# A change to a kernel

A Trainium2 kernel in raw Bass. Each change is traced through the code before it is run; then its result is given, and at the end why.

## The inputs

From the reference program:

~~~python
D_MODEL = 2048
BATCH = 1
SEQ = 256
DEPTH = 2
HEAD_DIM = 128
GRID_W = 64
BLOCK = 128
EPS = 1e-6
A_HEADS = 8
NA_ROWS = 8
NA_COLS = 16
B_Q_HEADS = 8
B_KV_HEADS = 2
AXIAL_THETA = 10000.0
C_Q_HEADS = 12
C_KV_HEADS = 4
C_WINDOW = 128
C_SIDE_BLOCKS = -(-C_WINDOW // BLOCK)
D_DILATIONS = ((128, 1), (512, 4), (2048, 16))
D_GROUPS = len(D_DILATIONS)
D_SLOTS = 4
D_Q_HEADS = D_GROUPS * D_SLOTS
ROPE_THETA = 500000.0
ROPE_DIMS = HEAD_DIM // 4
FFN_HIDDEN = ((-(-8 * D_MODEL // 3)) + 255) // 256 * 256
N_EVEN = (DEPTH + 1) // 2
N_ODD = DEPTH // 2
AB_IN = (3 * A_HEADS + B_Q_HEADS + 2 * B_KV_HEADS) * HEAD_DIM
AB_OUT = (A_HEADS + B_Q_HEADS) * HEAD_DIM
CD_IN = (C_Q_HEADS + 2 * C_KV_HEADS + D_Q_HEADS + 2 * D_SLOTS) * HEAD_DIM
CD_OUT = (C_Q_HEADS + D_SLOTS) * HEAD_DIM
kernel_name = "hybrid_natten_axial_window_dilated_encoder"
_drawn_inputs = setup_inputs
def setup_inputs(seed: int = 0) -> dict:
    key = jax.random.key(seed)
    ks = jax.random.split(key, 20)
    nrm = lambda k, shape, sc: jax.random.normal(k, shape, jnp.float32) * sc
    gain = lambda k, shape: 1.0 + 0.05 * jax.random.normal(k, shape, jnp.float32)
    return {
        "x": nrm(ks[0], (BATCH, SEQ, D_MODEL), 1.0),
        "attn_norm": gain(ks[1], (DEPTH, D_MODEL)),
        "ffn_norm": gain(ks[2], (DEPTH, D_MODEL)),
        "ab_w_in": nrm(ks[3], (N_EVEN, D_MODEL, AB_IN), D_MODEL ** -0.5),
        "ab_w_out": nrm(ks[4], (N_EVEN, AB_OUT, D_MODEL), AB_OUT ** -0.5),
        "a_q_norm": gain(ks[5], (N_EVEN, HEAD_DIM)),
        "a_k_norm": gain(ks[6], (N_EVEN, HEAD_DIM)),
        "a_rpb": nrm(ks[7], (N_EVEN, A_HEADS, 2 * NA_ROWS - 1, 2 * NA_COLS - 1), 0.5),
        "b_q_norm": gain(ks[8], (N_EVEN, HEAD_DIM)),
        "b_k_norm": gain(ks[9], (N_EVEN, HEAD_DIM)),
        "cd_w_in": nrm(ks[10], (N_ODD, D_MODEL, CD_IN), D_MODEL ** -0.5),
        "cd_w_out": nrm(ks[11], (N_ODD, CD_OUT, D_MODEL), CD_OUT ** -0.5),
        "c_q_norm": gain(ks[12], (N_ODD, HEAD_DIM)),
        "c_k_norm": gain(ks[13], (N_ODD, HEAD_DIM)),
        "c_sink": nrm(ks[14], (N_ODD, C_Q_HEADS), 0.5),
        "d_q_norm": gain(ks[15], (N_ODD, HEAD_DIM)),
        "d_k_norm": gain(ks[16], (N_ODD, HEAD_DIM)),
        "w_gate": nrm(ks[17], (DEPTH, D_MODEL, FFN_HIDDEN), D_MODEL ** -0.5),
        "w_up": nrm(ks[18], (DEPTH, D_MODEL, FFN_HIDDEN), D_MODEL ** -0.5),
        "w_down": nrm(ks[19], (DEPTH, FFN_HIDDEN, D_MODEL), FFN_HIDDEN ** -0.5),
    }
def setup_inputs(seed=0):
    import zlib
    import numpy as np
    out = dict(_drawn_inputs(seed))
    spreads = {}
    factors = {'attn_norm': 2.739,
     'a_q_norm': 5.45,
     'a_k_norm': 6.192,
     'b_q_norm': 8.0,
     'b_k_norm': 8.0,
     'c_q_norm': 8.0,
     'c_k_norm': 8.0,
     'c_sink': 8.0,
     'd_q_norm': 8.0,
     'd_k_norm': 8.0}
    for name, (base, spread) in spreads.items():
        noise = np.random.default_rng([zlib.crc32(name.encode()), seed]).standard_normal(out[name].shape)
        drawn = base * np.exp(spread * noise) if base else spread * noise
        out[name] = __import__('jax').numpy.asarray(drawn.astype(out[name].dtype))
    for name, factor in factors.items():
        out[name] = (out[name] * factor).astype(out[name].dtype)
    return out
~~~

## The kernel

This version passes the check below. Parts that the changes do not touch are left out, as marked.

~~~python
from contextlib import ExitStack
import concourse.bass as bass
from concourse import mybir
F32 = mybir.dt.float32
F32R = mybir.dt.float32r
BF16 = mybir.dt.bfloat16
ALU = mybir.AluOpType
ACT = mybir.ActivationFunctionType
AX = mybir.AxisListType
P = 128
SEQ = 256
TOK = SEQ // P
D_MODEL = 2048
FFN = 5632
DH = 128
N = 512
KC = D_MODEL // P
HC = FFN // P
XT = D_MODEL // N
HT = FFN // N
EPS = 1e-6
SCALE = DH ** -0.5
LOWEST = -2.0 ** 127
RING = 4
LEAD = RING - 1
UC = 2
KU = KC // UC
# ... lines 28 to 33 stand in the diff
            (0, "q_c", 0), (1, "q_c", 4), (2, "q_c", 8), (9, "v_d", 0)]
AB_MOVED = 12
AB_ITEMS = ([("b", h, 26 + 3 * h, None, 36 + 3 * h) for h in range(8)]
            + [("a", h, t, None, t + 10) for h, t in enumerate((50, 53, 56, 59))]
            + [("a", h, t, t + 4, t + 6) for h, t in zip(range(4, 8), (72, 73, 74, 75))])
# ... lines 39 to 49 left out
class Mixer:
    def __init__(self, layer, tiles, items, chunks, fills, heads_before, qk_before, finished_before, last_users):
# ... lines 52 to 75 left out
        last = dict(last_users)
# ... lines 77 to 103 left out
        for p, (_, k, h0) in enumerate(self.tiles):
# ... lines 105 to 107 left out
def plan():
    ph, u, a, b, f, th = {}, 0, 0, 0, 0, 2 * XT
# ... lines 110 to 112 left out
    for layer, (tiles, items, chunks) in enumerate(((AB_TILES, AB_ITEMS, AB_CHUNKS), (CD_TILES, CD_ITEMS, CD_CHUNKS))):
# ... lines 114 to 116 left out
        u, a, f = u + KU * len(tiles), a + len(tiles), m.fills
        heads, qk, finished = heads + len(items), qk + len(m.qk_tiles), finished + len(m.finish_rank)
        last_users = m.last_users
        ph["out", layer] = dict(u=u, a=a, b=b, f=f, th=th)
        u, a, b, th = u + KU * XT, a + XT - 1, b + 1, th + 2 * XT
# ... lines 122 to 128 stand in the diff
class Steps:
    def __init__(self, eng, sem):
        self.eng, self.sem, self.n = eng, sem, 0
    def then(self, ins):
        self.n += 1
        ins.then_inc(self.sem, 1)
        self.eng.wait_ge(self.sem, self.n)
def encoder(nc, x, attn_gain, ffn_gain, ab_w_in, ab_w_out, a_gain, a_bias, b_gain, cd_w_in, cd_w_out,
            cd_gain, cd_gain_rot, sink, w_gate, w_up, w_down, ident, ident16, masks, axial, partial, out):
    ph, mixers, n_units = plan()
    with ExitStack() as ctx:
        def sb(name, shape, dt=F32, c=ctx):
            return c.enter_context(nc.sbuf_tensor(name, shape, dt))
        def sem(name):
            return ctx.enter_context(nc.semaphore(name))
        psum = ctx.enter_context(nc.psum_tensor("psum", [P, 8, N], F32))
        ACC = [psum[:, 0:2, :], psum[:, 2:4, :]]
        SCORES = 2
# ... lines 147 to 163 left out
        minus_half = sb("minus_half", [P, TOK * 4])
        rowmax = sb("rowmax", [P, 4, TOK])
        negmax = sb("negmax", [P, 4, TOK])
        denom = sb("denom", [P, 4, TOK])
        sinkexp = sb("sinkexp", [P, 4, TOK])
# ... lines 169 to 176 stand in the diff
        stage = [sb(f"stage{k}", [P, TOK, N]) for k in range(4)]
        probs = sb("probs", [P, 3, TOK, SEQ])
        turn_sb = sb("turn_sb", [P, 4, SEQ])
        land_sb = sb("land_sb", [P, 4, TOK, 4, 32])
        with ExitStack() as ab:
# ... lines 182 to 213 left out
        ht_hi = sb("ht_hi", [P, HC, SEQ], F32R)
        ht_lo = sb("ht_lo", [P, HC, SEQ], F32R)
# ... lines 216 to 229 left out
        w_loaded = [sem(f"w_loaded{s}") for s in range(RING)]
        hi_ready = sem("hi_ready")
        lo_ready = sem("lo_ready")
        unit_used = sem("unit_used")
        acc_done = [sem("acc0_done"), sem("acc1_done")]
        acc_free = [sem("acc0_free"), sem("acc1_free")]
# ... lines 236 to 239 left out
        tile_split = sem("tile_split")
        x_stored = sem("x_stored")
        ssq_done = sem("ssq_done")
# ... lines 243 to 261 left out
        negmax_ready = sem("negmax_ready")
        exp_done = sem("exp_done")
        probs_ready = sem("probs_ready")
        o_full = sem("o_full")
        ot_hi_ready = sem("ot_hi_ready")
        ot_ready = sem("ot_ready")
# ... lines 268 to 273 stand in the diff
            for f in fills:
                eng.wait_ge(t_read[f % 2], f // 2 + 1)
        def o_bank():
            return psum[:, OBANK, 0:SEQ]
        def heads_of(s, n):
            return s[:, :, 0:n * DH].rearrange("p t (h d) -> p t h d", d=DH)
# ... lines 280 to 322 left out
        def wait_residual(eng, layer, name, n):
            pair, use = residual_use(layer, name, n)
# ... lines 325 to 329 left out
        def split_count(layer, name, half):
            return ph[name, layer]["th"] - 2 * XT + half + 1
        RES = {("out", 0): 0, ("down", 0): XT, ("out", 1): 2 * XT, ("down", 1): 3 * XT}
        LN_OF = {("out", 0): 1, ("down", 0): 2, ("out", 1): 3}
# ... lines 334 to 341 left out
        def _(sp):
            def load(u, slot, src, c0, n, cols, first=False):
                if not first:
                    sp.wait_ge(lo_ready, u - RING + 1)
                rows = src[c0 * P:(c0 + n) * P, cols].rearrange("(c p) n -> p c n", p=P)
                sp.dma_start(w_raw[:, slot, 0:n, :], rows).then_inc(w_loaded[slot], 16)
# ... lines 348 to 352 left out
            def load_input(h):
                cols = slice(h * UC * P, (h + 1) * UC * P)
# ... lines 355 to 385 left out
            def move_probs(v):
                m = mixers[0]
                for n in range(AB_MOVED):
                    slot, use = n % 2, n // 2
# ... lines 390 to 430 left out
            for layer in range(2):
# ... lines 432 to 454 left out
                for i, (n, k) in enumerate(OUT_UNITS):
                    move_blocks(layer, KU * len(m.tiles) + i)
                    if layer == 0:
                        move_probs(KU * len(m.tiles) + i)
                    load(ph["out", layer]["u"] + i, i % RING, w_out[layer], m.chunks[UC * k], UC,
                         slice(n * N, n * N + N))
                with sp.Fori(0, HT) as i:
                    for half, w in enumerate((w_gate[layer], w_up[layer])):
# ... lines 463 to 468 stand in the diff
        @block.tensor
        def _(pe):
            def unit(u, slot, hi, lo, chunks, pair, use, first, last):
                if isinstance(u, int) and u == 0:
                    for c, chunk in enumerate(chunks):
                        pe.wait_ge(*((half_lo, 1) if c == 0 else (lo_ready, 1)))
                        for tok in range(TOK):
                            ts = slice(tok * P, tok * P + P)
                            acc = ACC[pair][:, tok, :]
                            nc.tensor.matmul(acc, hi[:, chunk, ts], w_hi[:, slot, c, :], start=c == 0, stop=False)
                            nc.tensor.matmul(acc, hi[:, chunk, ts], w_lo[:, slot, c, :], start=False, stop=False)
                            mm = nc.tensor.matmul(acc, lo[:, chunk, ts], w_hi[:, slot, c, :], start=False, stop=False)
                    mm.then_inc(unit_used, 1)
                    return
                pe.wait_ge(lo_ready, u + 1)
                for tok in range(TOK):
                    if first:
                        pe.wait_ge(acc_free[pair], use * TOK + (tok + 1 - TOK)) if use_positive(use, tok) else None
                    ts = slice(tok * P, tok * P + P)
                    for c, chunk in enumerate(chunks):
                        acc = ACC[pair][:, tok, :]
# ... lines 490 to 492 left out
                        mm = nc.tensor.matmul(acc, lo[:, chunk, ts], w_hi[:, slot, c, :], start=False, stop=end)
                    if last and tok == 0:
                        mm.then_inc(acc_done[pair], 1)
# ... lines 496 to 501 left out
            def transposes(src, bank):
                for c in range(2):
                    for tok in range(TOK):
                        mm = nc.tensor.transpose(t_bank(bank)[:, c, tok * P:tok * P + P], src(c, tok), ident_sb[:])
                mm.then_inc(t_full, 1)
            def attention(layer, t):
                m = mixers[layer]
                for n, (kind, h, _, at, _) in enumerate(m.items):
                    if t == at:
# ... lines 511 to 513 left out
                        slot = 0 if kind == "d" else n % 3
                        transposes(lambda kt, qt: probs[:, slot, qt, kt * P:kt * P + P], 0)
                for n in m.pv:
                    kind, h, _, _, at = m.items[n]
                    if t == at:
# ... lines 519 to 534 left out
                        for kt in range(TOK):
                            pt = landed_probs(layer, n, kt) if m.moved(n) else pt_of(layer, n)[:, kt, :]
                            mm = nc.tensor.matmul(o_bank(), vt[:, kt, vh * DH:vh * DH + DH], pt,
                                                  start=kt == 0, stop=kt == TOK - 1)
                        mm.then_inc(o_full, 1)
                for n, (kind, h, at, *_) in enumerate(m.items):
                    if t == at:
# ... lines 542 to 547 left out
                        for tok in range(TOK):
                            b = m.banks[n][0]
                            dst = psum[:, SCORES + b, tok * SEQ:tok * SEQ + SEQ]
                            mm = nc.tensor.matmul(dst, query(kind, h, tok), keys(kind, kh), start=True, stop=True)
                        if kind == "d":
                            for par in range(2):
                                for g in range(1, 3):
                                    b, at0 = m.banks[n][1], par * SEQ + (g - 1) * P
                                    mm = nc.tensor.matmul(psum[:, SCORES + b, at0:at0 + P], query(kind, 4 * g + h, par),
# ... lines 557 to 572 left out
            for layer in range(2):
                m, pi, po, pu, pd = mixers[layer], *(ph[s, layer] for s in ("in", "out", "up", "down"))
                for p in range(len(m.tiles)):
                    for k in range(KU):
                        t = KU * p + k
                        if p == 0:
                            if layer == 0:
                                wait_read(pe, k)
                            else:
                                pe.wait_ge(tile_split, split_count(0, "down", k))
# ... lines 583 to 586 left out
                for i, (n, k) in enumerate(OUT_UNITS):
# ... lines 588 to 591 left out
                    pair, use = residual_use(layer, "out", n)
# ... lines 593 to 595 left out
                def up_tile(i, first):
                    for half in range(2):
                        for k in range(KU):
                            if first and half == 0:
                                pe.wait_ge(tile_split, split_count(layer, "out", k))
                            unit(i * (2 * KU) + (pu["u"] + half * KU + k), k % RING, xt_hi, xt_lo, (2 * k, 2 * k + 1),
                                 half, i + (pu["a"] if half == 0 else pu["b"]), k == 0, k == KU - 1)
# ... lines 603 to 608 stand in the diff
                            pe.wait_ge(tile_split, split_count(layer, "up", (c0 + nch - 1) // 2))
                        unit(n * DU + (pd["u"] + k), k % RING, ht_hi, ht_lo, range(c0, c0 + nch), 0, n + pd["a"],
                             k == 0, k == DU - 1)
                down_tile(0, True)
                with pe.Fori(0, XT - 1) as j:
                    down_tile(j + 1, False)
        @block.scalar
        def _(act):
            def split(u, slot, n=UC, ring_full=True):
                act.wait_ge(w_loaded[slot], loads(u, slot))
                if ring_full:
                    act.wait_ge(unit_used, u - RING + 1)
                nc.scalar.activation(w_hi[:, slot, 0:n, :], w_raw[:, slot, 0:n, :], ACT.Copy).then_inc(hi_ready, 1)
            def loads(u, slot):
                if isinstance(u, int):
                    return 16 * (u // RING + 1)
                return u * (16 // RING) + 16 - (16 // RING) * slot
            def tok_done(pair, tok, uses, units):
                if tok == 0:
                    act.wait_ge(acc_done[pair], uses)
                else:
                    act.wait_ge(unit_used, units)
# ... lines 631 to 640 left out
            def residual_ssq(layer, name, n):
                wait_residual(act, layer, name, n)
                act.wait_ge(ssq_done, n + XT * LN_OF[name, layer])
# ... lines 644 to 646 left out
                ins.then_inc(ssq_done, 1)
            def residual_hi(layer, name, n):
# ... lines 649 to 653 left out
                for half in range(2):
                    for c in range(2 * half, 2 * half + 2):
                        if moved(name, n):
                            dst = xt_hi[:, n * 4 + c, :].rearrange("p (t a i) -> p t a i", t=TOK, a=4)
                            src = landed_chunk(c)
                        else:
                            dst, src = chunk_of(xt_hi, n * 4, c), turn_sb[:, c, :]
                        ins = nc.scalar.activation(dst, src, ACT.Copy, scale=gain_of(gain, n * 4, c))
                    ins.then_inc(t_hi, 1)
# ... lines 663 to 670 stand in the diff
                    tok_done(0, tok, i + (pu["a"] + 1), i * (2 * KU) + (pu["u"] + KU))
                    ins = nc.scalar.activation(stage[0][:, tok, :], ACC[0][:, tok, :], ACT.Silu,
                                               scale=rstd[:, 2 * layer + 1, tok:tok + 1])
                    ins.then_inc(acc_free[0], 1)
            def hidden_hi(layer, i):
                act.wait_ge(turned, turn_count(layer, "up", i))
                for half in range(2):
                    nc.scalar.activation(ht_hi[:, bass.ds(i * 4 + 2 * half, 2), :], turn_sb[:, 2 * half:2 * half + 2, :],
                                         ACT.Copy).then_inc(t_hi, 1)
            def evacuate(layer, p):
                m, pi = mixers[layer], ph["in", layer]
                _, kind, h0 = m.tiles[p]
                if p == 0 and layer:
                    act.wait_ge(rstd_ready, 2 * layer + 1)
                    act.wait_ge(x_stored, RES["out", layer] + 1)
# ... lines 686 to 688 left out
                for tok in range(TOK):
                    tok_done(0, tok, pi["a"] + p + 1, pi["u"] + KU * (p + 1))
                    scale = rstd[:, 2 * layer, tok:tok + 1]
                    acc = ACC[0][:, tok, :]
                    if kind == "kv_b":
                        nc.scalar.activation(v_b[:, tok, :], acc[:, 2 * DH:], ACT.Copy)
                        nc.scalar.activation(raw[:, tok, 0:2 * DH], acc[:, 0:2 * DH], ACT.Copy).then_inc(acc_free[0], 1)
# ... lines 696 to 710 left out
            def attention(layer, t):
                m = mixers[layer]
                for n in m.pv:
                    kind, h, _, _, at = m.items[n]
# ... lines 715 to 719 left out
                for q, p in enumerate(m.qk_tiles):
                    _, kind, h0 = m.tiles[p]
                    cols = 2 * DH if kind == "kv_b" else N
# ... lines 723 to 801 left out
            for layer in range(2):
                m, pi, po, pu, pd = mixers[layer], *(ph[s, layer] for s in ("in", "out", "up", "down"))
                for p in range(len(m.tiles)):
                    for k in range(KU):
# ... lines 806 to 833 left out
                        if layer == 1 and p == 4 and k == 1:
                            act.wait_ge(masks_loaded, MASKS)
                            for par in range(2):
                                for g in range(2):
                                    nc.scalar.activation(mask_d[:, par, 1, g * P:g * P + P],
                                                         dilated_masks()[:, g, par, par::2],
                                                         ACT.Copy).then_inc(masks_ready, 1)
# ... lines 841 to 851 left out
                def up_tile(i, first):
                    for half in range(2):
                        for k in range(KU):
                            if half == 1 and k == LEAD:
                                if first:
                                    act.wait_ge(rstd_ready, 2 * layer + 2)
                                    act.wait_ge(x_stored, RES["down", layer] + 1)
                                silu(layer, i)
                            split(i * (2 * KU) + (pu["u"] + half * KU + k), k % RING)
                            if first and half == 0 and k == LEAD + 2:
                                residual_ssq(layer, "out", XT - 1)
                            if first and half == 0 and k == LEAD + 3:
                                residual_hi(layer, "out", XT - 1)
                            if not first and half == 0 and k == LEAD + 3:
                                hidden_hi(layer, i - 1)
# ... lines 867 to 889 stand in the diff
            step = Steps(dve, dve_step)
            nc.vector.memset(stage[3][:, 0, :], 0.0).then_inc(warm_ready, 1)
            def split(u, slot, n=UC):
                dve.wait_ge(hi_ready, u + 1)
                nc.vector.tensor_tensor(w_lo[:, slot, 0:n, :], w_raw[:, slot, 0:n, :],
                                        w_hi[:, slot, 0:n, :].bitcast(F32), ALU.subtract).then_inc(lo_ready, 1)
            def tok_done(pair, tok, uses, units):
                if tok == 0:
                    dve.wait_ge(acc_done[pair], uses)
                else:
                    dve.wait_ge(unit_used, units)
            def fill_to_xt(hi_count, bank, chunk, gain, gain_col):
                dve.wait_ge(t_hi, hi_count)
                for c in range(2):
                    hi = xt_hi[:, bass.ds(chunk + c, 1), :].rearrange("p c t -> p (c t)")
                    lo = xt_lo[:, bass.ds(chunk + c, 1), :].rearrange("p c t -> p (c t)")
                    ins = nc.vector.scalar_tensor_tensor(out=lo, in0=t_bank(bank)[:, c, :],
                                                         scalar=gain_x[:, gain, bass.ds(gain_col + c, 1)],
# ... lines 908 to 919 stand in the diff
                for tok in range(TOK):
                    tok_done(pair, tok, use + 1, residual_units(layer, name, n))
                    ins = nc.vector.tensor_tensor(stage[0][:, tok, :], ACC[pair][:, tok, :],
                                                  x_res[:, tok, bass.ds(n * N, N)], ALU.add)
                    ins.then_inc(acc_free[pair], 1)
            def turn(layer, name, n, q):
                if q == 0:
                    dve.wait_ge(t_hi, n * 2 + ph[name, layer]["th"])
                    if name == "up":
                        dve.wait_ge(acc_free[1], n * 2 + (2 * ph[name, layer]["b"] + 2))
                    else:
                        wait_residual(dve, layer, name, n)
                    if name == "out":
                        dve.wait_ge(blocks_out, 16 * (mixers[layer].move0 + len(mixers[layer].qk_tiles) + 2))
                src = stage[1 if name == "up" else 0][:].rearrange("p t (c r j) -> p r c t j", c=4, r=4)
                dst = turn_sb[:].rearrange("p c (t q i) -> p q c t i", t=TOK, q=4)
                for r in range(4):
                    ins = nc.vector.transpose(dst[32 * r:32 * r + 32, q], src[32 * q:32 * q + 32, r])
                if q == 3:
                    ins.then_inc(turned, 1)
# ... lines 940 to 943 left out
            def residual_lo(layer, name, n):
# ... lines 945 to 949 left out
                for half in range(2):
                    dve.wait_ge(t_hi, n * 2 + (ph[name, layer]["th"] + half + 1))
                    for c in range(2 * half, 2 * half + 2):
# ... lines 953 to 958 left out
                        for part, src, high in parts:
                            ins = nc.vector.scalar_tensor_tensor(out=part, in0=src,
# ... lines 961 to 966 left out
            def hidden(layer, i):
                pu = ph["up", layer]
                dve.wait_ge(acc_free[0], i * 2 + (2 * pu["a"] + 2))
                for tok in range(TOK):
                    tok_done(1, tok, i + (pu["b"] + 1), (i + 1) * (2 * KU) + pu["u"])
                    ins = nc.vector.scalar_tensor_tensor(out=stage[1][:, tok, :], in0=ACC[1][:, tok, :],
                                                         scalar=rstd[:, 2 * layer + 1, tok:tok + 1],
                                                         in1=stage[0][:, tok, :], op0=ALU.mult, op1=ALU.mult)
                    ins.then_inc(acc_free[1], 1)
            def hidden_lo(layer, i):
                dve.wait_ge(turned, turn_count(layer, "up", i))
                for half in range(2):
                    dve.wait_ge(t_hi, i * 2 + (ph["up", layer]["th"] + half + 1))
                    cs = bass.ds(i * 4 + 2 * half, 2)
                    ins = nc.vector.tensor_tensor(ht_lo[:, cs, :], turn_sb[:, 2 * half:2 * half + 2, :],
                                                  ht_hi[:, cs, :].bitcast(F32), ALU.subtract)
                    ins.then_inc(tile_split, 1)
            def rotate_axial(which, n0, n1, n2):
# ... lines 985 to 987 left out
                for tok in range(TOK):
                    for s in range(2):
                        pair = "p h (a s j) -> p h a s j"
# ... lines 991 to 993 left out
                        ins = nc.vector.tensor_tensor(dst, src, sin.unsqueeze(1).broadcast_to([P, nh, 2, DH // 4]),
# ... lines 995 to 997 left out
            def rotate_partial(which, dst, n1, n0, n2):
                cos = partial_sb[:, which, 0].unsqueeze(2).broadcast_to([P, TOK, 4, 32])
                nc.vector.tensor_tensor(n1, n2, cos, ALU.mult)
                for s in range(2):
                    sin = partial_sb[:, which, 1, :, 16 * s:16 * s + 16].unsqueeze(2).broadcast_to([P, TOK, 4, 16])
                    ins = nc.vector.tensor_tensor(n0[:, :, :, 16 * s:16 * s + 16], n2[:, :, :, 16 - 16 * s:32 - 16 * s],
# ... lines 1004 to 1087 left out
            def attention(layer, t):
# ... lines 1089 to 1098 left out
                for q, p in enumerate(m.qk_tiles):
                    _, kind, h0 = m.tiles[p]
# ... lines 1101 to 1103 left out
                for n, (kind, h, at, *_) in enumerate(m.items):
                    s = n % 4
                    if t == at + 1:
# ... lines 1107 to 1110 left out
                        if kind == "a":
                            dve.wait_ge(bias_loaded[h % 2], 16 * (h // 2 + 1))
                            b = m.banks[n][0]
                            for tok in range(TOK):
                                src = psum[:, SCORES + b, tok * SEQ:tok * SEQ + SEQ]
                                ins = nc.vector.scalar_tensor_tensor(out=logit_sb[:, n % 2, tok], in0=src,
# ... lines 1117 to 1124 left out
                        if kind in "cd":
# ... lines 1126 to 1130 left out
                            for tok in range(TOK):
                                cols = slice(tok * SEQ, tok * SEQ + SEQ)
# ... lines 1133 to 1148 left out
                        else:
                            ins = nc.vector.scalar_tensor_tensor(out=negmax[:, s], in0=rowmax[:, s], scalar=-1.0, in1=sr,
# ... lines 1151 to 1155 left out
                    if t == m.exp_tick(n) + 1:
# ... lines 1157 to 1159 left out
                        if kind == "d":
                            step.then(nc.vector.tensor_tensor(probs[:, 1, :, 0:P], probs[:, 1, :, 0:P],
                                                              probs[:, 1, :, P:SEQ], ALU.add))
                            for par in range(2):
                                ins = nc.vector.tensor_tensor(probs[:, 0, par, par::2], probs[:, 0, par, par::2],
# ... lines 1165 to 1167 left out
                        slot = 0 if kind == "d" else n % 3
# ... lines 1169 to 1177 left out
                        elif m.moved(n):
                            dve.wait_ge(probs_ready, m.head0 + n + 1)
                            if n >= 2:
                                dve.wait_ge(probs_out[n % 2], 16 * (n // 2))
                            dst = turned_probs(n % 2).rearrange("p (b g i) -> p g b i", b=4, g=TOK * 2)
                            blocked = probs[:, slot].rearrange("p t (c b j) -> p (t c) b j", c=2, b=4)
# ... lines 1184 to 1189 stand in the diff
                    for k in range(KU):
                        if layer == 1 and p == 0 and k == LEAD - 1:
                            residual_add(0, "down", XT - 1)
                        if layer == 0 and p == 0 and k == 0:
                            input_lo(0)
                        if layer == 0 and p == 0 and k == 0:
                            dve.wait_ge(half_hi, 1)
                            nc.vector.tensor_tensor(w_lo[:, 0, 0, :], w_raw[:, 0, 0, :], w_hi[:, 0, 0, :].bitcast(F32),
                                                    ALU.subtract).then_inc(half_lo, 1)
                            input_lo(1)
                            dve.wait_ge(hi_ready, 1)
                            nc.vector.tensor_tensor(w_lo[:, 0, 1, :], w_raw[:, 0, 1, :], w_hi[:, 0, 1, :].bitcast(F32),
                                                    ALU.subtract).then_inc(lo_ready, 1)
# ... lines 1203 to 1264 left out
                def down_tile(n, first):
                    for k, (_, nch) in enumerate(DOWN_UNITS):
                        if k == LEAD - 1:
                            if first:
                                hidden(layer, HT - 1)
                            else:
                                residual_add(layer, "down", n - 1)
                        split(n * DU + (pd["u"] + k), k % RING, nch)
# ... lines 1273 to 1289 stand in the diff
            step.then(nc.gpsimd.memset(minus_half[:], -0.5))
            nc.gpsimd.sem_inc(x_stored, 1)
            nc.gpsimd.sem_inc(stored, 16 * TOK)
            def norm_rstd(ln):
                pool.wait_ge(msq_ready, ln + 1)
                step.then(nc.gpsimd.tensor_scalar(msq_eps[:], msq[:], 1.0 / D_MODEL, EPS, ALU.mult, ALU.add))
# ... lines 1296 to 1309 left out
            def keep_residual(layer, name):
                if name == "out":
                    for n in range(XT):
                        wait_residual(pool, layer, name, n)
                        nc.gpsimd.tensor_copy(x_res[:, :, n * N:n * N + N], stage[0][:]).then_inc(x_stored, 1)
# ... lines 1315 to 1327 left out
def rope_tables(pos, dims, theta):
    import numpy as np
    half = dims // 2
# ... lines 1331 to 1334 left out
def kernel(**inputs):
# ... lines 1336 to 1340 left out
    cols, rows_n, kr, win = 64, SEQ // 64, min(8, SEQ // 64), 16
# ... lines 1342 to 1364 left out
    pair = np.stack([by_partition(pc), by_partition(psn)], 1)
# ... lines 1366 to 1395 left out
~~~

## The check

Each version is built for the chip and then run in the instruction-level simulator with its race detector on. The run must end, and the outputs must be finite and agree with the reference within bounds. A version can fail by a data race, a semaphore race, a deadlock, NaN or inf, wrong values, a read of memory that it has not written, or a refusal by the build. The simulator fills memory that was never written with NaN and refuses most reads of bytes that still belong to an earlier tile.

## Change 1, to the kernel above

~~~diff
--- before.py
+++ after.py
@@ -28,6 +28,15 @@
 DOWN_UNITS = [(k, 2) for k in range(0, 20, 2)] + [(k, 1) for k in range(20, 24)] + [(k, 2) for k in range(24, HC, 2)]
 DU = len(DOWN_UNITS)
 assert DU % RING == 0 and KU % RING == 0 and sum(n for _, n in DOWN_UNITS) == HC
+PAIRS = HC // 2
+SEVEN = (3, 6, 9, 12, 15, 18)
+PLAIN_END = 19
+TWIN_UNITS = [(j, p) for p in range(PLAIN_END) for j in range(2)]
+TWIN_UNITS += [(j, p) for j in range(2) for p in range(PLAIN_END, PAIRS)]
+TU = len(TWIN_UNITS)
+TWIN_END = [max(i for i, (tile, _) in enumerate(TWIN_UNITS) if tile == j) for j in range(2)]
+SEVEN_END = 2 * SEVEN[-1] + 1
+assert TU % RING == 0 and SEVEN_END + LEAD < TWIN_END[0] + LEAD
 AB_TILES = [(8, "kv_b", 0), (6, "q_b", 0), (7, "q_b", 4), (0, "q_a", 0), (2, "k_a", 0), (4, "v_a", 0),
             (1, "q_a", 4), (3, "k_a", 4), (5, "v_a", 4)]
 CD_TILES = [(8, "k_d", 0), (5, "q_d", 0), (6, "q_d", 4), (7, "q_d", 8), (3, "k_c", 0), (4, "v_c", 0),
@@ -122,7 +131,7 @@
         ph["up", layer] = dict(u=u, a=a, b=b, f=f, th=th)
         u, a, b, th = u + 2 * KU * HT, a + HT, b + HT, th + 2 * HT
         ph["down", layer] = dict(u=u, a=a, b=b, f=f, th=th)
-        u, a = u + DU * XT, a + XT
+        u, a = u + (DU * XT if layer == 0 else TU * XT // 2), a + XT
         if layer == 0:
             th += 2 * XT
     return ph, mixers, u
@@ -169,8 +178,16 @@
         rdenom = sb("rdenom", [P, 4, TOK])
         sb("front_pad", [P, 96])
         x_res = sb("x_res", [P, TOK, D_MODEL])
-        xt_hi = sb("xt_hi", [P, KC, SEQ], F32R)
-        xt_lo = sb("xt_lo", [P, KC, SEQ], F32R)
+        with ExitStack() as norm:
+            xt_hi = sb("xt_hi", [P, KC, SEQ], F32R, c=norm)
+            xt_lo = sb("xt_lo", [P, KC, SEQ], F32R, c=norm)
+        t_raw = sb("t_raw", [P, 4, N])
+        t_hi_sb = sb("t_hi_sb", [P, 4, N], F32R)
+        t_lo_sb = sb("t_lo_sb", [P, 4, N], F32R)
+        s_raw = sb("s_raw", [P, 4, P])
+        a_raw = sb("a_raw", [P, UC, SEQ])
+        s_hi = sb("s_hi", [P, 4, P], F32R)
+        s_lo = sb("s_lo", [P, 4, P], F32R)
         w_raw = sb("w_raw", [P, RING, UC, N])
         w_hi = sb("w_hi", [P, RING, UC, N], F32R)
         w_lo = sb("w_lo", [P, RING, UC, N], F32R)
@@ -268,6 +285,24 @@
         dve_step = sem("dve_step")
         pool_step = sem("pool_step")
         stored = sem("stored")
+        s_summed = sem("s_summed")
+        s_hi_ready = sem("s_hi_ready")
+        s_ready = sem("s_ready")
+        t13_summed = sem("t13_summed")
+        t24_summed = sem("t24_summed")
+        th_ready = sem("th_ready")
+        tl_ready = sem("tl_ready")
+        seven_used = sem("seven_used")
+        p1_copied = sem("p1_copied")
+        combined = sem("combined")
+        x_combined = sem("x_combined")
+        added = sem("added")
+        def plain_bank(d, j, tok):
+            return psum[:, (4 if d == 0 else 0) + 2 * j + tok, :]
+        def seven_bank(d, which):
+            return psum[:, (0 if d == 0 else 4) + which, :]
+        def twin_unit(d, i):
+            return ph["down", 1]["u"] + TU * d + i
         def t_bank(f):
             return psum[:, TBANK + f % 2, :].rearrange("p (c t) -> p c t", c=2)
         def wait_read(eng, *fills):
@@ -463,6 +498,12 @@
                         for k in range(KU):
                             load(i * (2 * KU) + (ph["up", layer]["u"] + half * KU + k), k % RING, w, UC * k, UC,
                                  bass.ds(i * N, N))
+                if layer == 1:
+                    for d in range(XT // 2):
+                        for i, (j, p) in enumerate(TWIN_UNITS):
+                            n = 2 * d + j
+                            load(twin_unit(d, i), i % RING, w_down[1], UC * p, UC, slice(n * N, n * N + N))
+                    continue
                 with sp.Fori(0, XT) as n:
                     for k, (c0, nc_) in enumerate(DOWN_UNITS):
                         load(n * DU + (ph["down", layer]["u"] + k), k % RING, w_down[layer], c0, nc_, bass.ds(n * N, N))
@@ -603,6 +644,57 @@
                 up_tile(0, True)
                 with pe.Fori(0, HT - 1) as j:
                     up_tile(j + 1, False)
+                def three(acc, a_hi, a_lo, b_hi, b_lo, start, stop=False):
+                    nc.tensor.matmul(acc, a_hi, b_hi, start=start, stop=False)
+                    nc.tensor.matmul(acc, a_hi, b_lo, start=False, stop=False)
+                    return nc.tensor.matmul(acc, a_lo, b_hi, start=False, stop=stop)
+                def own(acc, p, c, tok, b_hi, b_lo, start, stop=False):
+                    ts = slice(tok * P, tok * P + P)
+                    return three(acc, ht_hi[:, UC * p + c, ts], ht_lo[:, UC * p + c, ts], b_hi, b_lo, start, stop)
+                def seven_products(d, i, p):
+                    s = len(SEVEN) * d + SEVEN.index(p)
+                    first, last = p == SEVEN[0], p == SEVEN[-1]
+                    a, b = i % RING, (i + 1) % RING
+                    if first:
+                        if d == 0:
+                            pe.wait_ge(acc_free[1], TOK * ph["down", 1]["b"])
+                            pe.wait_ge(acc_free[0], TOK * ph["down", 1]["a"])
+                        else:
+                            pe.wait_ge(added, TOK * 2)
+                    pe.wait_ge(lo_ready, twin_unit(d, i) + 1)
+                    own(seven_bank(d, 0), p, 0, 0, w_hi[:, a, 0, :], w_lo[:, a, 0, :], first, last)
+                    mm = own(plain_bank(d, 0, 0), p, 1, 0, w_hi[:, a, 1, :], w_lo[:, a, 1, :], False)
+                    mm.then_inc(unit_used, 1)
+                    pe.wait_ge(lo_ready, twin_unit(d, i + 1) + 1)
+                    pe.wait_ge(s_ready, s + 1)
+                    mm = three(plain_bank(d, 1, 0), s_hi[:, 3, :], s_lo[:, 3, :], w_hi[:, b, 1, :], w_lo[:, b, 1, :], False)
+                    mm.then_inc(unit_used, 1)
+                    pe.wait_ge(tl_ready, 2 * s + 2)
+                    three(seven_bank(d, 1), s_hi[:, 0, :], s_lo[:, 0, :], t_hi_sb[:, 0, :], t_lo_sb[:, 0, :], first, last)
+                    three(seven_bank(d, 3), s_hi[:, 2, :], s_lo[:, 2, :], t_hi_sb[:, 1, :], t_lo_sb[:, 1, :], first, last)
+                    three(seven_bank(d, 2), s_hi[:, 1, :], s_lo[:, 1, :], t_hi_sb[:, 2, :], t_lo_sb[:, 2, :], first, last)
+                    own(plain_bank(d, 0, 1), p, 1, 1, t_hi_sb[:, 3, :], t_lo_sb[:, 3, :], False).then_inc(seven_used, 1)
+                def plain_unit(d, i, j, p):
+                    if p == 0 and j == 0 and d:
+                        pe.wait_ge(combined, d)
+                    pe.wait_ge(lo_ready, twin_unit(d, i) + 1)
+                    for tok in range(TOK):
+                        for c in range(UC):
+                            mm = own(plain_bank(d, j, tok), p, c, tok, w_hi[:, i % RING, c, :], w_lo[:, i % RING, c, :],
+                                     p == 0 and c == 0, i == TWIN_END[j] and c == UC - 1)
+                        if i == TWIN_END[j] and tok == 0:
+                            mm.then_inc(acc_done[0], 1)
+                    mm.then_inc(unit_used, 1)
+                if layer == 1:
+                    for d in range(XT // 2):
+                        for i, (j, p) in enumerate(TWIN_UNITS):
+                            if d == 0:
+                                pe.wait_ge(tile_split, split_count(1, "up", p))
+                            if p not in SEVEN:
+                                plain_unit(d, i, j, p)
+                            elif j == 0:
+                                seven_products(d, i, p)
+                    continue
                 def down_tile(n, first):
                     for k, (c0, nch) in enumerate(DOWN_UNITS):
                         if first:
@@ -663,8 +755,48 @@
             def store(n):
                 dst = out.rearrange("(t p) n -> p t n", p=P)
                 for tok in range(TOK):
-                    act.wait_ge(acc_free[0], n * 2 + (2 * ph["down", 1]["a"] + tok + 1))
-                    act.dma_start(dst[:, tok, bass.ds(n * N, N)], stage[0][:, tok, :]).then_inc(stored, 16)
+                    act.wait_ge(added, TOK * n + tok + 1)
+                    act.dma_start(dst[:, tok, n * N:n * N + N], stage[n % 2][:, tok, :]).then_inc(stored, 16)
+            def split_lower(u, slot):
+                act.wait_ge(w_loaded[slot], loads(u, slot))
+                act.wait_ge(unit_used, u - RING + 1)
+                nc.scalar.activation(w_hi[:, slot, 1, :], w_raw[:, slot, 1, :], ACT.Copy).then_inc(hi_ready, 1)
+            def sums_hi(s, half):
+                if s:
+                    act.wait_ge(seven_used, s)
+                act.wait_ge(t13_summed if half == 0 else t24_summed, s + 1)
+                nc.scalar.activation(t_hi_sb[:, 2 * half:2 * half + 2, :], t_raw[:, 2 * half:2 * half + 2, :],
+                                     ACT.Copy).then_inc(th_ready, 1)
+            def rows_hi(s):
+                if s:
+                    act.wait_ge(seven_used, s)
+                act.wait_ge(s_summed, s + 1)
+                nc.scalar.activation(s_hi[:], s_raw[:], ACT.Copy).then_inc(s_hi_ready, 1)
+            def twin_tiles():
+                for d in range(XT // 2):
+                    for i, (j, p) in enumerate(TWIN_UNITS):
+                        u = twin_unit(d, i)
+                        if p in SEVEN and j == 1:
+                            split_lower(u, i % RING)
+                        else:
+                            split(u, i % RING)
+                        if d == 0 and i == LEAD + 3:
+                            hidden_hi(1, HT - 1)
+                        if p in SEVEN and j == 0:
+                            rows_hi(len(SEVEN) * d + SEVEN.index(p))
+                        for half in range(2):
+                            before = i - 1 - half
+                            if before >= 0 and TWIN_UNITS[before][0] == 1 and TWIN_UNITS[before][1] in SEVEN:
+                                sums_hi(len(SEVEN) * d + SEVEN.index(TWIN_UNITS[before][1]), half)
+                        if i == SEVEN_END + LEAD:
+                            act.wait_ge(seven_used, len(SEVEN) * (d + 1))
+                            if d:
+                                act.wait_ge(x_combined, d)
+                            nc.scalar.activation(stage[2][:, 0, :], seven_bank(d, 0), ACT.Copy).then_inc(p1_copied, 1)
+                        if d == 1 and i in (1, LEAD + 2):
+                            store(0 if i == 1 else 1)
+                store(2)
+                store(3)
             def silu(layer, i):
                 pu = ph["up", layer]
                 for tok in range(TOK):
@@ -867,23 +999,23 @@
                 up_tile(0, True)
                 with act.Fori(0, HT - 1) as j:
                     up_tile(j + 1, False)
+                if layer == 1:
+                    twin_tiles()
+                    continue
                 def down_tile(n, first):
                     for k, (_, nch) in enumerate(DOWN_UNITS):
                         split(n * DU + (pd["u"] + k), k % RING, nch)
                         if first:
                             if k == LEAD + 3:
                                 hidden_hi(layer, HT - 1)
-                        elif layer == 0:
+                        else:
                             if k == LEAD + 2:
                                 residual_ssq(layer, "down", n - 1)
                             if k == LEAD + 3:
                                 residual_hi(layer, "down", n - 1)
-                        elif k == LEAD + 1:
-                            store(n - 1)
                 down_tile(0, True)
                 with act.Fori(0, XT - 1) as j:
                     down_tile(j + 1, False)
-            store(XT - 1)
             act.wait_ge(stored, 16 * TOK * (XT + 1))
         @block.vector
         def _(dve):
@@ -908,12 +1040,8 @@
                                                          in1=hi.bitcast(F32), op0=ALU.mult, op1=ALU.subtract)
                 ins.then_inc(t_read[bank], 1)
             def residual_add(layer, name, n):
-                if (name, layer) == ("down", 1):
-                    dve.wait_ge(x_stored, RES[name, layer] + 1)
-                    dve.wait_ge(stored, n * (16 * TOK) + 16 * TOK)
-                else:
-                    dve.wait_ge(x_stored, n + (RES[name, layer] + 1))
-                    dve.wait_ge(ssq_done, n + XT * LN_OF[name, layer])
+                dve.wait_ge(x_stored, n + (RES[name, layer] + 1))
+                dve.wait_ge(ssq_done, n + XT * LN_OF[name, layer])
                 if name == "out" and isinstance(n, int) and 1 <= n <= 2:
                     dve.wait_ge(blocks_ready, mixers[layer].move0 + len(mixers[layer].qk_tiles) + n)
                 pair, use = residual_use(layer, name, n)
@@ -1184,6 +1312,91 @@
                             nc.vector.transpose(dst, blocked).then_inc(probs_turned, 1)
             def input_lo(h):
                 fill_to_xt(h + 1, h % 2, 2 * h, 0, 2 * h)
+            def row_sums(s, p):
+                if s == 0:
+                    dve.wait_ge(unit_used, ph["down", 1]["u"])
+                else:
+                    dve.wait_ge(s_ready, s)
+                dve.wait_ge(tile_split, split_count(1, "up", p))
+                pair = slice(UC * p, UC * p + UC)
+                step.then(nc.vector.tensor_tensor(a_raw[:], ht_hi[:, pair, :].bitcast(F32), ht_lo[:, pair, :].bitcast(F32),
+                                                  ALU.add))
+                a11, a12, a21, a22 = (a_raw[:, c, tok * P:tok * P + P] for tok in range(TOK) for c in range(UC))
+                nc.vector.tensor_tensor(s_raw[:, 2, :], a21, a11, ALU.subtract)
+                step.then(nc.vector.tensor_tensor(s_raw[:, 0, :], a21, a22, ALU.add))
+                step.then(nc.vector.tensor_tensor(s_raw[:, 1, :], s_raw[:, 0, :], a11, ALU.subtract))
+                nc.vector.tensor_tensor(s_raw[:, 3, :], a12, s_raw[:, 1, :], ALU.subtract).then_inc(s_summed, 1)
+            def seven_operands(d, i, p):
+                s = len(SEVEN) * d + SEVEN.index(p)
+                a, b = i % RING, (i + 1) % RING
+                dve.wait_ge(hi_ready, twin_unit(d, i + 1) + 1)
+                if s:
+                    dve.wait_ge(tl_ready, 2 * s)
+                b12, b22 = w_raw[:, b, 0, :], w_raw[:, b, 1, :]
+                nc.vector.tensor_tensor(t_raw[:, 0, :], b12, w_raw[:, a, 0, :], ALU.subtract)
+                nc.vector.tensor_tensor(t_raw[:, 1, :], b12, b22, ALU.subtract).then_inc(t13_summed, 1)
+                dve.wait_ge(t13_summed, s + 1)
+                step.then(nc.vector.tensor_tensor(t_raw[:, 2, :], b22, t_raw[:, 0, :], ALU.subtract))
+                nc.vector.tensor_tensor(t_raw[:, 3, :], w_raw[:, a, 1, :], t_raw[:, 2, :],
+                                        ALU.subtract).then_inc(t24_summed, 1)
+                nc.vector.tensor_tensor(w_lo[:, a, :, :], w_raw[:, a, :, :], w_hi[:, a, :, :].bitcast(F32),
+                                        ALU.subtract).then_inc(lo_ready, 1)
+                nc.vector.tensor_tensor(w_lo[:, b, 1, :], b22, w_hi[:, b, 1, :].bitcast(F32),
+                                        ALU.subtract).then_inc(lo_ready, 1)
+                dve.wait_ge(s_hi_ready, s + 1)
+                nc.vector.tensor_tensor(s_lo[:], s_raw[:], s_hi[:].bitcast(F32), ALU.subtract).then_inc(s_ready, 1)
+                for half in range(2):
+                    dve.wait_ge(th_ready, 2 * s + half + 1)
+                    two = slice(2 * half, 2 * half + 2)
+                    nc.vector.tensor_tensor(t_lo_sb[:, two, :], t_raw[:, two, :], t_hi_sb[:, two, :].bitcast(F32),
+                                            ALU.subtract).then_inc(tl_ready, 1)
+            def combine(d):
+                def cols(j):
+                    return slice((2 * d + j) * N, (2 * d + j) * N + N)
+                dve.wait_ge(seven_used, len(SEVEN) * (d + 1))
+                dve.wait_ge(x_stored, RES["down", 1] + 1)
+                nc.vector.tensor_tensor(x_res[:, 0, cols(0)], seven_bank(d, 0), x_res[:, 0, cols(0)], ALU.add)
+                dve.wait_ge(p1_copied, d + 1)
+                step.then(nc.vector.tensor_tensor(stage[2][:, 1, :], seven_bank(d, 2), stage[2][:, 0, :], ALU.add))
+                nc.vector.tensor_tensor(stage[3][:, 0, :], seven_bank(d, 1), stage[2][:, 1, :], ALU.add)
+                step.then(nc.vector.tensor_tensor(stage[3][:, 1, :], seven_bank(d, 3), stage[2][:, 1, :], ALU.add))
+                nc.vector.tensor_tensor(stage[2][:, 0, :], seven_bank(d, 1), stage[3][:, 1, :],
+                                        ALU.add).then_inc(combined, 1)
+                nc.vector.tensor_tensor(x_res[:, 0, cols(1)], stage[3][:, 0, :], x_res[:, 0, cols(1)], ALU.add)
+                nc.vector.tensor_tensor(x_res[:, 1, cols(0)], stage[3][:, 1, :], x_res[:, 1, cols(0)], ALU.add)
+                dve.wait_ge(combined, d + 1)
+                nc.vector.tensor_tensor(x_res[:, 1, cols(1)], stage[2][:, 0, :], x_res[:, 1, cols(1)],
+                                        ALU.add).then_inc(x_combined, 1)
+            def output_add(n):
+                d, j = n // 2, n % 2
+                dve.wait_ge(x_combined, d + 1)
+                if d:
+                    dve.wait_ge(stored, 3 * 16 * TOK)
+                for tok in range(TOK):
+                    tok_done(0, tok, ph["down", 1]["a"] + n + 1, twin_unit(d, TWIN_END[j]) + 1)
+                    nc.vector.tensor_tensor(stage[j][:, tok, :], plain_bank(d, j, tok), x_res[:, tok, n * N:n * N + N],
+                                            ALU.add).then_inc(added, 1)
+            def twin_tiles():
+                for d in range(XT // 2):
+                    for i, (j, p) in enumerate(TWIN_UNITS):
+                        if d == 0 and i == LEAD - 1:
+                            hidden(1, HT - 1)
+                        if d == 1 and i == LEAD - 1:
+                            output_add(1)
+                        if p not in SEVEN:
+                            split(twin_unit(d, i), i % RING)
+                        elif j == 0:
+                            seven_operands(d, i, p)
+                        if d == 0 and LEAD - 1 <= i < LEAD + 3:
+                            turn(1, "up", HT - 1, i - LEAD + 1)
+                        if d == 0 and i == LEAD + 4:
+                            hidden_lo(1, HT - 1)
+                        if j == 0 and p + 1 in SEVEN:
+                            row_sums(len(SEVEN) * d + SEVEN.index(p + 1), p + 1)
+                        if i == SEVEN_END + LEAD:
+                            combine(d)
+                    output_add(2 * d)
+                output_add(XT - 1)
             for layer in range(2):
                 m, pi, po, pu, pd = mixers[layer], *(ph[s, layer] for s in ("in", "out", "up", "down"))
                 for p in range(len(m.tiles)):
@@ -1273,17 +1486,19 @@
                         if LEAD - 1 <= k < LEAD + 3:
                             if first:
                                 turn(layer, "up", HT - 1, k - LEAD + 1)
-                            elif layer == 0:
+                            else:
                                 turn(layer, "down", n - 1, k - LEAD + 1)
                         if k == LEAD + 4:
                             if first:
                                 hidden_lo(layer, HT - 1)
-                            elif layer == 0:
+                            else:
                                 residual_lo(layer, "down", n - 1)
+                if layer == 1:
+                    twin_tiles()
+                    continue
                 down_tile(0, True)
                 with dve.Fori(0, XT - 1) as j:
                     down_tile(j + 1, False)
-            residual_add(1, "down", XT - 1)
         @block.gpsimd
         def _(pool):
             step = Steps(pool, pool_step)
~~~

### Trace

1. The diff in order.
   - Constants: `SEVEN`, `TWIN_UNITS`, `TU`=44, `TWIN_END`=[40, 43], `SEVEN_END`=37.
   - `plan`: layer 1 down takes 2×44 units.
   - SBUF: `xt_hi`/`xt_lo` are released, and seven t/s/a buffers take their place.
   - Semaphores: twelve are added. Bank helpers: plain 4–7 and seven 0–3 for d=0, swapped for d=1.
   - SP: loads in twin order.
   - PE: `seven_products` and `plain_unit`.
   - ACT: `split_lower`, `sums_hi`, `rows_hi`, `p1_copied`, and stores moved to `added`.
   - DVE: `row_sums`, `seven_operands`, `combine`, `output_add`; the layer 1 branch of `residual_add` goes.

2. Space and overlay. The released pair is 2×16×256×4 = 32 KiB per partition. The new buffers are 3×8 KiB plus 4×2 KiB = 32 KiB, so `w_raw` keeps its address. Could a new write overtake a PE read of `xt_*`? The first new write is `a_raw`, after `dve.wait_ge(unit_used, ph["down", 1]["u"])`, which covers every up unit. `t_raw` follows on DVE, and `s_hi` and `t_hi_sb` follow through `s_summed` and `t13_summed`. Each new buffer is written before it is read under its own name.

3. Algebra. The operands are a11=(tok0,c0), a12=(tok0,c1), a21 and a22; B11=`w[a,0]`, B21=`w[a,1]`, B12=`w[b,0]`, B22=`w[b,1]`. The rows hold S1=a21+a22, S2=S1−a11, −S3=a21−a11, S4=a12−S2. The columns hold T1=B12−B11, −T3=B12−B22, T2=B22−T1, −T4=B21−T2. Banks 0..3 receive P1, S1T1, S2T2 and S3T3, with both signs flipped in the last. A12·B21 goes to plain(j0,tok0), S4·B22 to plain(j1,tok0), A22·(−T4) to plain(j0,tok1). `combine` forms U2=P1+S2T2, then U2+S1T1 for tok0 j1, U2+S3T3 for tok1 j0, and that plus S1T1 for tok1 j1. This is the Winograd form with the right destinations.

4. Ring, first seven pair: p=3, i=6 and 7, slots 2 and 3. DVE waits `hi_ready` for unit 7, so both loads are seen through ACT. It reads `w_raw` for the T sums before either `lo_ready`, so SP's reload cannot pass those reads. `w_lo[b,0]` is not written, and PE reads only `[b,1]`. PE raises `unit_used` once after the last use of slot a and once after slot b, in unit order. The middle pair p=9 is i=18, 19, slots 2 and 3; the last, p=18, is i=36, 37, slots 0 and 1. 44 is a multiple of 4, so d=1 starts at slot 0.

5. Can the pair deadlock? For p=3, DVE holds at `th_ready` 1 and then 2, served by ACT at i=8 and i=9. ACT's split at i=9 needs units through 5 used, and its load needs `lo_ready` through unit 5; neither needs T. `rows_hi` at i=6 needs `row_sums`, run by DVE at i=4. `hidden_hi` at ACT i=6 needs turns made at DVE i=2..5, and `hidden_lo` at i=7 follows. PE needs `tl_ready` only after releasing both units. Pairs are six units apart, so no cycle forms.

6. Reuse of T and S. `t_raw` for s+1 waits `tl_ready` 2(s+1), which implies both T casts were read. `s_raw` waits `s_ready`, which follows `s_hi_ready`. ACT's writes of `t_hi_sb` and `s_hi` wait `seven_used` s; DVE's low parts wait on ACT's results. Dependent DVE operations have semaphore waits: `step.then` for S1, S2 and T2, `t13_summed` for T1, and `combined` for the final sum. The warning on stale same-engine reads is thereby met.

7. Accumulation. Each plain bank starts at p=0, c=0, and each seven bank starts at p=3, one group per bank. The seven terms use `start=False` after p=0..2, so they add. The last writers of plain j=0 and j=1 are i=40 and i=43. `acc_done[0]` rises on tok0's end, while tok1 lies in another bank.

8. Bank handover. For d=0, seven banks 0–3 wait both `acc_free` counts at the end of up. For d=1, plain on 0–3 waits `combined` 1, whose increment follows all PSUM reads of `combine(0)`; seven on 4–7 waits `added` 4, after outputs 0 and 1. `output_add(1)` runs at DVE d=1 i=2, before PE's p=3, so this closes without a loop.

9. Does `combine` collide with ACT? At i=40 ACT does `stage[2][:, 0, :], seven_bank(d, 0)` after `seven_used`. DVE's first add also reads `seven_bank(d, 0)`, placed before `dve.wait_ge(p1_copied, d + 1)`. No semaphore orders these two reads. The Trainium skill, on PSUM, states that ScalarE and VectorE reads of one bank and quadrant at once collide. Timing separates them here: ACT issues the copy of 512 elements directly after its split 40 raises `hi_ready`; DVE must then subtract 1024 fp32 elements for unit 40 before `combine`. By the skill's rates that subtraction is above 1 µs, against about 0.6 µs for the copy. Both are reads, so no bytes depend on their order, but the gap rests on durations alone. The other `combine` reads follow `p1_copied`.

10. Stores. `stored` starts at 32; stores 0 and 1 bring it to 96, exactly `3 * 16 * TOK`, before `output_add(2)` rewrites `stage[0]`. Store 1 at ACT i=5 needs `added` 4 from DVE i=2. The final wait of 160 equals 32+4×32. `x_res` waits `x_stored` 13 and is read after `x_combined`. For d=1, ACT rewrites `stage[2]` after `x_combined` 1.

11. Legality. VectorE adds take one PSUM input each, PSUM products are fp32 of 512 columns, and GPSIMD gains nothing. Earlier use of `stage[2]` and `stage[3]` in layer 1 is in lines left out.

12. Weighing. Counts, operands and reuse close. The riskiest new access is the unordered pair of reads of `seven_bank(d, 0)`: it changes no data and is held apart by DVE's preceding split, which waits on `hi_ready`. A check that treats unordered reads of one bank as a conflict would make it B. The forecast is a pass, with that reservation.

Verdict before the run: it passes the check (chance of passing: 62 in 100).

### Result

The version failed with a data race.

~~~text
PsumBankConflict: PSUM bank conflict (core 0): DVE READ(psum) and the earlier Activation READ(psum) both use PSUM bank 0, partitions 0-31, and nothing orders them: the earlier instruction is Activation instruction #1122 and engine DVE is only synchronized with Activation instructions through #1121.
Prior Instruction I-9834 : ACT Activation wait:S[seven_used]>=6 out=[dt.float32@stage2_set:[[1024, 128], [1, 512]]] in=[dt.float32@psum_set:[[4096, 128], [1, 512]], 0, 1, 0] func=ActivationFunctionType.Copy  update:S[p1_copied]++1
Current Instruction I-12476 : DVE TensorTensor wait:S[x_stored]>=13 out=[dt.float32@x_res_set:[[4096, 128], [1, 512]]] in=[dt.float32@psum_set:[[4096, 128], [1, 512]], dt.float32@x_res_set:[[4096, 128], [1, 512]]] op=AluOpType.add 
~~~

## Trying a fix

Step 9 already found this. ACT #1122 (I-9834) is the bank 0 copy that raises `p1_copied`; DVE's I-12476, wait `x_stored>=13`, is the first add of `combine(0)`, placed before `dve.wait_ge(p1_copied, d + 1)` and synchronized only through #1121. That wait must precede the add.

~~~diff
--- before.py
+++ after.py
@@ -1356,6 +1356,6 @@
                 dve.wait_ge(seven_used, len(SEVEN) * (d + 1))
                 dve.wait_ge(x_stored, RES["down", 1] + 1)
+                dve.wait_ge(p1_copied, d + 1)
                 nc.vector.tensor_tensor(x_res[:, 0, cols(0)], seven_bank(d, 0), x_res[:, 0, cols(0)], ALU.add)
-                dve.wait_ge(p1_copied, d + 1)
                 step.then(nc.vector.tensor_tensor(stage[2][:, 1, :], seven_bank(d, 2), stage[2][:, 0, :], ALU.add))
                 nc.vector.tensor_tensor(stage[3][:, 0, :], seven_bank(d, 1), stage[2][:, 1, :], ALU.add)
~~~

The wait orders both rounds' reads of `seven_bank(d, 0)` after ACT's copy. No cycle forms: that copy needs `seven_used` 6 or 12 and, for d=1, `x_combined` 1, all raised without the moved add; `split` 40 comes first on both engines. No count or space changes. The second round's handover through `combined` and `added` also closes. The remaining risk is a hidden fault after the first `combine`, or the changed rounding of the outputs. Chance of passing: 85 in 100.

The patched version passed the check.

The run confirms that ordering DVE's first add after `p1_copied` closes the reported pair and that the check finds nothing further; the patched version was not run on a chip. The patch cures the fault and gives up only the possible overlap of that add with ACT's copy, which the PSUM rule forbids. One forecast clause needs limiting: "all raised without the moved add" holds within one round, since `x_combined` 1 follows round 0's moved add.

## Why change 1 failed

Two engines' accesses to one PSUM bank and quadrant need an order, reads included: the Trainium skill's PSUM page. Before, only DVE read the accumulators in layer 1's down phase.

On a chip, overlapping reads would raise `PSUM_COLLISION` and mostly return wrong data, by the PSUM page. Whether they would overlap is not run: ACT's copy likely ends before DVE finishes split 40, but durations alone keep them apart.

The trace in hindsight. Step 9 found the exact pair, wrote "No semaphore orders these two reads", and then dismissed it by timing and with "no bytes depend on their order". The second reason contradicts the page that step cites: colliding reads mostly return wrong data. The first is no ordering, and the check rejects two engines' accesses to one PSUM bank and quadrant that nothing orders. Its estimate also starts ACT's copy "directly after its split 40", although both engines first wait for `seven_used` 6: if PE raised that count only after DVE's split 40, it would release both reads together.

Step 12 then made the ruling depend on whether the check counts reads, although the PSUM rule includes reads against reads. Steps 3, 8 and 10 hold, and the patched version's pass showed no second fault.

To carry over. When a change lets two engines access one PSUM bank in the same 32-partition quadrant, even if both only read, find the semaphore wait or chain of waits that puts one access after the other's completion; a shared wait on the producer, or an estimate of durations, does not order them.
